# A change to a kernel

A Trainium2 kernel in raw Bass. Each change is traced through the code before it is run; then its result is given, and at the end why.

## The inputs

From the reference program:

~~~python
D_MODEL = 1024
BATCH = 1
SEQ = 256
DEPTH = 2
GRID_W = 64
CTX_LEN = 256
N_MIXERS = 2
DIFF_HEAD_DIM = 64
DIFF_HEADS = D_MODEL // (2 * DIFF_HEAD_DIM)
GQA_HEAD_DIM = 128
GQA_Q_HEADS = D_MODEL // GQA_HEAD_DIM
GQA_KV_HEADS = 2
GQA_GROUP = GQA_Q_HEADS // GQA_KV_HEADS
Q_BLOCK = 128
ROPE_THETA = 10000.0
N_GROUPS = 4
EXPERTS_PER_GROUP = 8
N_EXPERTS = N_GROUPS * EXPERTS_PER_GROUP
EXPERT_TOP_K = 2
EXPERT_HIDDEN = D_MODEL // 4
N_MOD = 6
LN_EPS = 1e-5
RMS_EPS = 1e-6
DEEPNORM_ALPHA = (2 * DEPTH) ** 0.25
DEEPNORM_BETA = (8 * DEPTH) ** -0.25
N_DIFF_LAYERS = (DEPTH + 1) // 2
N_GQA_LAYERS = DEPTH // 2
kernel_name = "hybrid_diffattn_gqa_hmoe_prefix_dit"
~~~

The reference program's inputs, by name, type and shape:

~~~text
x: float32 [1, 256, 1024]
c: float32 [1, 1024]
ctx: float32 [1, 256, 1024]
c_ctx: float32 [1024]
w_mod: float32 [2, 1024, 6144]
b_mod: float32 [2, 6144]
ln_mix_g: float32 [2, 1024]
ln_mix_b: float32 [2, 1024]
ln_ffn_g: float32 [2, 1024]
ln_ffn_b: float32 [2, 1024]
diff_w_qkv: float32 [1, 1024, 3072]
diff_w_o: float32 [1, 1024, 1024]
diff_lambda_q1: float32 [1, 64]
diff_lambda_k1: float32 [1, 64]
diff_lambda_q2: float32 [1, 64]
diff_lambda_k2: float32 [1, 64]
diff_subln_g: float32 [1, 128]
gqa_w_qkv: float32 [1, 1024, 1536]
gqa_w_o: float32 [1, 1024, 1024]
gqa_q_norm_g: float32 [1, 128]
gqa_k_norm_g: float32 [1, 128]
moe_w_group: float32 [2, 1024, 4]
moe_b_group: float32 [2, 4]
moe_w_router: float32 [2, 1024, 32]
moe_b_router: float32 [2, 32]
moe_w_gate: float32 [2, 4, 8, 1024, 256]
moe_w_up: float32 [2, 4, 8, 1024, 256]
moe_w_down: float32 [2, 4, 8, 256, 1024]
~~~

## The kernel

This version passes the check below. Parts that the changes do not touch are left out, as marked.

~~~python
from contextlib import ExitStack
import math
import numpy as np
import concourse.bass as bass
from concourse import mybir
F32 = mybir.dt.float32
I32 = mybir.dt.int32
BF16 = mybir.dt.bfloat16
ALU = mybir.AluOpType
ACT = mybir.ActivationFunctionType
AX = mybir.AxisListType.X
P = 128
D = 1024
KT = D // P
SEQ, CTX = 256, 256
DEPTH = 2
GRID_W = 64
TILES = (SEQ + CTX) // P
CTX_TILES = CTX // P
N_MOD = 6
DIFF_D = 64
GQA_D = 128
GQA_HEADS, GQA_KV = 8, 2
N_GROUPS, PER_GROUP = 4, 8
N_EXP = N_GROUPS * PER_GROUP
HID = D // 4
LN_EPS, RMS_EPS = 1e-5, 1e-6
ALPHA = (2 * DEPTH) ** 0.25
ROPE_THETA = 10000.0
CHUNK = 64
FAR = 65536
# ... lines 32 to 37 stand in the diff
C_ALL = C_MISC + 8
def constants():
    c = np.zeros((P, C_ALL), np.float32)
    c[:, C_ID:C_ID + P] = np.eye(P)
    c[:, C_TRI:C_TRI + P] = np.arange(P)[:, None] < np.arange(P)[None, :]
    for base, d in ((C_ROPE0, DIFF_D), (C_ROPE1, GQA_D)):
        n = np.arange(SEQ)
        axis_dim = d // 2
        inv = np.float32(ROPE_THETA) ** (-np.arange(0, axis_dim, 2, dtype=np.float32) / np.float32(axis_dim))
        pos = np.stack([n // GRID_W, n % GRID_W], -1).astype(np.float32)
        ang = pos[:, :, None] * inv.astype(np.float32)
        cos, sin = np.cos(ang), np.sin(ang)
        full_cos = np.stack([cos, cos], 2).reshape(SEQ, d)
        full_sin = np.stack([-sin, sin], 2).reshape(SEQ, d)
        for t in range(2):
            c[:, base + t * d:base + (t + 1) * d] = full_cos[t * P:(t + 1) * P]
# ... lines 54 to 56 left out
    c[:, C_MISC] = p
    c[:, C_MISC + 1] = FAR + p // CHUNK
    c[:, C_MISC + 2] = 4 * p
    for t in range(4):
        c[:, C_MISC + 4 + t] = 512 * t - FAR
    return c
def bc(ap, axis, n):
    shape = list(ap.shape)
    shape.insert(axis, n)
    return ap.unsqueeze(axis).broadcast_to(shape)
class Chain:
    def __init__(self, eng, sem, count):
        self.eng, self.sem, self.count = eng, sem, count
# ... lines 70 to 73 left out
class WeightStream:
# ... lines 75 to 78 left out
    def add(self, src):
        self.items.append(src)
        return len(self.items) - 1
    def load_until(self, sp, ring, last):
        while self.loaded < min(last, len(self.items)):
# ... lines 84 to 94 left out
    def level(self, n):
        return 16 * (self.first[n % UNITS] + n // UNITS + 1)
    def seal(self):
        self.first = list(self.fills)
def build(nc, a, consts, iota, out):
# ... lines 100 to 102 left out
    def lasting_sem(name):
        return ctx.enter_context(nc.semaphore(name))
    phase_sems = ExitStack()
    of_phases = []
    def sem(name):
        of_phases.append(phase_sems.enter_context(nc.semaphore(name)))
        return of_phases[-1]
# ... lines 110 to 120 left out
    cst = sb("cst", [P, C_ALL])
    cT = sb("cT", [P, KT, 2])
    small = sb("small", [P, 64])
    region = sb("region", [P, 19 * 1024])
    PS = ctx.enter_context(nc.psum_tensor("PS", [P, 8, 512], F32))
    ident = cst[:, C_ID:C_ID + P]
    tri = cst[:, C_TRI:C_TRI + P]
    table = sb("table", [1, 128], I32)
    y_dram = nc.dram_tensor("expert_rows", (4 * P * TILES, 512), F32, kind="Internal").ap()
    arrived = [lasting_sem(f"unit_arrived{i}") for i in range(UNITS)]
    unit_used = lasting_sem("unit_used")
    chain_sem = {e: lasting_sem(f"chain_{e}") for e in ("dve", "act", "pool")}
# ... lines 133 to 138 left out
    def reg(off, shape, dt=F32):
        n = int(np.prod(shape))
        v = region[:, off:off + (n if dt != BF16 else n // 2)]
        if dt != F32:
            v = v.bitcast(dt)
        if len(shape) == 1:
            return v
        names = "abcd"[:len(shape)]
        return v.rearrange(f"p ({' '.join(names)}) -> p {' '.join(names)}", **{m: s for m, s in zip(names, shape)})
    def mod_row(comp, cond, half):
        return 32 * (2 * (comp % 2) + half) + cond, comp // 2
    def spread_row(pe, bank, layer, row, third):
        sel = ident[:, row:row + 1].broadcast_to([P, P])
        return pe.matmul(PS[:, bank, :], sel, mods[:, layer, third, :], start=True, stop=True)
    def mod_units(ws, layer, third):
        return [ws.add(a["w_mod"][layer, k * P:(k + 1) * P, third * UNIT:(third + 1) * UNIT]) for k in range(KT)]
    def col_units(ws, w, c0):
        v = w.rearrange("(k p) c -> p k c", p=P)
        return [ws.add(v[:, 4 * h:4 * h + 4, c0:c0 + 512]) for h in range(2)]
# ... lines 158 to 162 left out
    def mod_third(pe, ws, units):
        for k, n in enumerate(units):
            pe.wait_ge(ws.arrived[n % UNITS], ws.level(n))
            for j in range(4):
                mm = pe.matmul(PS[32 * j:32 * j + 2, 7, :], cT[:, k, :], unit(ws, n)[:, 512 * j:512 * j + 512],
                               start=(k == 0), stop=(k == KT - 1))
# ... lines 169 to 184 left out
    s_rows = lasting_sem("norm_rows_in")
# ... lines 186 to 189 left out
    def copy_mods(act, layer, third):
        for j in range(4):
            ins = act.activation(mods[32 * j:32 * j + 2, layer, third, :], PS[32 * j:32 * j + 2, 7, :], ACT.Copy)
        return ins
    crow = reg(0, [P])
    with nc.Block() as block:
        @block.sync
        def _(sp):
            sp.dma_start(cst[:, :], consts).then_inc(s_in, 16)
# ... lines 199 to 216 left out
        def _(pe):
            pe.wait_ge(s_in, 80)
            pe.transpose(PS[:, 0, 0:16], crow[0:16, :], ident[0:16, 0:16]).then_inc(s_ct, 1)
# ... lines 220 to 222 left out
        def _(act):
            act.wait_ge(s_ct, 1)
            act.activation(cT[:, :, :].rearrange("p k c -> p c k"),
                           PS[:, 0, 0:16].rearrange("p (c k) -> p c k", c=2), ACT.Silu).then_inc(s_cs, 1)
            act.wait_ge(unit_used, KT)
# ... lines 228 to 230 left out
    def add_bias(layer, thirds, tag):
        s_b = sem(f"bias_in{tag}")
        brow = reg(0, [3, 512])
        with nc.Block() as block:
# ... lines 235 to 241 left out
            def _(dve):
                dve.wait_ge(s_b, 128)
                for j in range(4):
                    rows = mods[32 * j:32 * j + 2, layer, thirds[0]:thirds[-1] + 1, :]
                    dve.tensor_tensor(rows, rows, brow[32 * j:32 * j + 2, 0:len(thirds), :], ALU.add)
    O_HT = 0
    hT = reg(O_HT, [KT, 512])
    def modulated_columns(layer):
        modT = reg(16 * 1024, [4, P])
        modT1 = reg(16 * 1024 + 512, [4, P])
# ... lines 252 to 255 left out
        with nc.Block() as block:
            @block.tensor
            def _(pe):
                for b in range(4):
                    mm = pe.transpose(PS[:, 0, b * P:(b + 1) * P], mods[:, layer, 0, b * P:(b + 1) * P], ident)
                mm.then_inc(s_mt, 1)
                for k in range(KT):
                    if k >= 4:
                        pe.wait_ge(s_xte, k - 3)
                    for t in range(TILES):
                        mm = pe.transpose(PS[:, 1 + k % 4, t * P:(t + 1) * P], xres[:, t, k * P:(k + 1) * P], ident)
                    mm.then_inc(s_xt, 1)
            @block.vector
            def _(dve):
# ... lines 270 to 272 left out
                link(dve.tensor_scalar(modT1, modT, 1.0, None, ALU.add))
                for k in range(KT):
                    dve.wait_ge(s_xt, k + 1)
                    for cond in range(2):
                        s_col = mod_row(0, cond, k // 4)[0]
                        a_col = mod_row(1, cond, k // 4)[0]
                        ins = dve.tensor_scalar(hT[:, k, cond * 256:cond * 256 + 256],
                                                PS[:, 1 + k % 4, cond * 256:cond * 256 + 256],
                                                modT1[:, k % 4, a_col:a_col + 1], modT[:, k % 4, s_col:s_col + 1],
                                                ALU.mult, ALU.add)
                    ins.then_inc(s_xte, 1)
    qT0 = reg(4096, [4, 2, 512])
    kT0 = reg(8192, [4, 512])
    v0 = reg(10240, [TILES, 512])
    o0 = reg(12288, [TILES, D])
    pbuf = reg(16384, [2, 2, 512])
    aTb = reg(18432, [2, 512])
    def qkv0(hg):
# ... lines 291 to 305 left out
        with nc.Block() as block:
            @block.sync
            def _(sp):
                ws0.load_until(sp, ring, used[0] + 6 + 8 * sum(t is not None for t in third_of) + UNITS)
            @block.tensor
            def _(pe):
                def turn(i):
# ... lines 313 to 315 left out
                    for b in range(4):
                        mm = pe.transpose(PS[:, 4 + i % 2, b * P:(b + 1) * P], tmp[:, i % 2, b * P:(b + 1) * P], ident)
                    mm.then_inc(s_tr, 1)
                n_third = 0
                for i, (c, t) in enumerate(steps):
# ... lines 321 to 326 left out
                    for k in range(KT):
                        mm = pe.matmul(PS[:, i % 4, :], hT[:, k, t * P:(t + 1) * P], unit_cols(ws0, units, k),
                                       start=(k == 0), stop=(k == KT - 1))
# ... lines 330 to 332 left out
                    if t == TILES - 1:
                        pe.transpose(PS[:, 6, 0:P], ident, ident).then_inc(unit_used, 1)
                    if 2 <= i < 10:
                        turn(i - 2)
                    if t == TILES - 1 and third_of[c] is not None:
# ... lines 338 to 343 left out
            def _(act):
                def turn_copy(i):
# ... lines 346 to 348 left out
                    if c == 0:
                        if i == 0:
                            act.wait_ge(s_z, 1)
                        act.activation(qT0[0:64, :, 0, t * P:(t + 1) * P], bank[0:64], ACT.Copy)
                        act.activation(qT0[64:128, :, 1, t * P:(t + 1) * P], bank[64:128], ACT.Copy).then_inc(s_te, 1)
                    else:
                        act.activation(kT0[:, :, t * P:(t + 1) * P], bank, ACT.Copy).then_inc(s_te, 1)
                n_third = 0
                for i, (c, t) in enumerate(steps):
                    if not rotated[i]:
# ... lines 359 to 362 left out
                        act.activation(dst, PS[:, i % 4, :], ACT.Copy).then_inc(s_ae, 1)
                    if 2 <= i < 10:
                        turn_copy(i - 2)
                    if t == TILES - 1 and third_of[c] is not None:
# ... lines 367 to 382 left out
        used[0] += 6 + 8 * sum(t is not None for t in third_of)
    def rotate(dve, link, src, dst, tmp, d, base, t):
        cos = cst[:, base + t * d:base + (t + 1) * d]
        sin = cst[:, base + (2 + t) * d:base + (3 + t) * d]
# ... lines 387 to 393 left out
        for h in range(2):
            link(dve.tensor_tensor(t5[:, :, :, h, :], s5[:, :, :, 1 - h, :], bc(sn[:, :, h, :], 1, n), ALU.mult))
        link(dve.tensor_tensor(d3, s3, bc(cos, 1, n), ALU.mult))
        return dve.tensor_tensor(dst, dst, tmp, ALU.add)
    def attention(tag, iters, maps, q_of, k_of, v_of, keys_of, o_of, scale):
# ... lines 399 to 410 left out
        with nc.Block() as block:
            @block.tensor
            def _(pe):
# ... lines 414 to 421 left out
                def turn(i):
# ... lines 423 to 426 left out
                    for b in range(nk // P):
                        mm = pe.transpose(PS[:, 4 + i % 2, b * P:(b + 1) * P], pbuf[:, i % 2, 0, b * P:(b + 1) * P], ident)
# ... lines 429 to 446 left out
            def _(dve):
                link = dve_chain(dve)
                def maxima(i):
# ... lines 450 to 453 left out
                    link(dve.tensor_reduce(nb[:, i % 2, 0:maps], PS[:, 2 * (i % 2):2 * (i % 2) + maps, 0:nk], AX, ALU.max))
                    dve.tensor_scalar(nb[:, i % 2, 0:maps], nb[:, i % 2, 0:maps], -scale, None, ALU.mult).then_inc(s_nb, 1)
                def norm(i):
# ... lines 457 to 461 left out
                    if maps == 1:
                        dve.tensor_scalar(p0, p0, rs[:, b, 0:1], None, ALU.mult).then_inc(s_pn, 1)
                        return
                    p1 = pbuf[:, b, 1, 0:nk]
                    link(dve.tensor_scalar(p1, p1, rs[:, b, 1:2], small[:, 16:17], ALU.mult, ALU.mult))
                    dve.scalar_tensor_tensor(out=p0, in0=p0, scalar=rs[:, b, 0:1], in1=p1, op0=ALU.mult, op1=ALU.add)\
# ... lines 468 to 474 left out
            def _(act):
# ... lines 476 to 484 left out
                def turn_copy(i):
# ... lines 486 to 489 left out
                    act.activation(aTb[:, i % 2, 0:nk], PS[:, 4 + i % 2, 0:nk], ACT.Copy).then_inc(s_at, 1)
                def o_copy(i):
                    act.wait_ge(s_pv, i + 1)
                    act.activation(o_of(iters[i]), PS[:, 6 + i % 2, 0:P], ACT.Copy).then_inc(s_o, 1)
# ... lines 494 to 500 left out
    def diff_lambda():
# ... lines 502 to 505 left out
        rows = reg(18432, [4, DIFF_D])
        with nc.Block() as block:
# ... lines 508 to 514 left out
            def _(dve):
# ... lines 516 to 518 left out
                link(dve.tensor_tensor(r4[:, :, 0, :], r4[:, :, 0, :], r4[:, :, 1, :], ALU.mult))
                dve.tensor_reduce(small[:, 12:14], r4[:, :, 0, :], AX, ALU.add).then_inc(s_d, 1)
                dve.wait_ge(s_e, 1)
                link(dve.tensor_tensor(small[:, 16:17], small[:, 15:16], small[:, 14:15], ALU.subtract))
                dve.tensor_scalar(small[:, 16:17], small[:, 16:17], -init, None, ALU.add)
                dve.tensor_scalar(small[:, 21:22], small[:, 20:21], 1.0 - init, None, ALU.mult)
# ... lines 525 to 528 left out
    def turn_o(layer, tiles, o, oT):
        s_ss = sem(f"o_squares{layer}")
        s_dn = sem(f"o_scaled{layer}")
# ... lines 532 to 535 left out
        nt = len(tiles)
        ss = small[:, 24:24 + nt * 8].rearrange("p (t h) -> p t h", t=nt)
        junk = pbuf[:, 0, :, :]
        with nc.Block() as block:
# ... lines 540 to 545 left out
            def _(dve):
                link = dve_chain(dve)
                if layer == 0:
                    sqr = junk.rearrange("p a b -> p (a b)")
                    for t in range(nt):
                        link(dve.tensor_tensor(sqr, o[:, t, :], o[:, t, :], ALU.mult))
                        link(dve.tensor_reduce(ss[:, t, :], sqr.rearrange("p (h e) -> p h e", h=8), AX, ALU.add))
                    dve.tensor_scalar(ss, ss, 1.0 / P, RMS_EPS, ALU.mult, ALU.add).then_inc(s_vr, 1)
                    dve.wait_ge(s_sq, 1)
                    link(dve.reciprocal(ss, ss))
                    for t in range(nt):
                        o3 = o[:, t, :].rearrange("p (h e) -> p h e", h=8)
                        dve.tensor_tensor(o3, o3, bc(ss[:, t, :], 2, P), ALU.mult).then_inc(s_dn, 1)
                for t in range(nt):
                    for h in range(2):
# ... lines 561 to 564 left out
                        if layer == 0:
                            dve.tensor_scalar(dst, src, small[:, 21:22], None, ALU.mult).then_inc(s_te, 1)
# ... lines 567 to 569 left out
            def _(pe):
                for t in range(nt):
                    if layer == 0:
                        pe.wait_ge(s_dn, t + 1)
                    for h in range(2):
# ... lines 575 to 577 left out
                        for b in range(4):
                            mm = pe.transpose(PS[:, i % 4, b * P:(b + 1) * P],
                                              o[:, t, (4 * h + b) * P:(4 * h + b + 1) * P], ident)
                        mm.then_inc(s_tr, 1)
    def norm_tile(dve, link, y, t, stat, sem_var, sem_root, n):
        link(dve.tensor_tensor(y, y, PS[:, 0:2, :].rearrange("p a b -> p (a b)"), ALU.mult))
        link(dve.scalar_tensor_tensor(out=y, in0=xres[:, t, :], scalar=ALPHA, in1=y, op0=ALU.mult, op1=ALU.add))
        for h in range(2):
            last = dve.bn_stats(stat[:, 6 * h:6 * h + 6], y[:, 512 * h:512 * h + 512])
        link(last)
        link(dve.bn_aggr(stat[:, 12:14], stat[:, 0:12].rearrange("p (a b) -> p a b", a=2)))
        dve.tensor_scalar(stat[:, 14:15], stat[:, 13:14], LN_EPS, None, ALU.add).then_inc(sem_var, 1)
        dve.wait_ge(sem_root, n)
        link(dve.reciprocal(stat[:, 15:16], stat[:, 14:15]))
        link(dve.tensor_scalar(y, y, stat[:, 12:13], stat[:, 15:16], ALU.subtract, ALU.mult))
        link(dve.tensor_tensor(y, y, PS[:, 2:4, :].rearrange("p a b -> p (a b)"), ALU.mult))
        return dve.tensor_tensor(xres[:, t, :], y, PS[:, 4:6, :].rearrange("p a b -> p (a b)"), ALU.add)
    stat = small[:, 0:16]
    def project_o(layer, tiles, oT, units, ws):
# ... lines 597 to 601 left out
        s_dn = sem(f"ln_done{layer}")
        ybuf = reg(16384, [2, D])
        nt = len(tiles)
        with nc.Block() as block:
# ... lines 606 to 609 left out
            def _(pe):
                for comp_row in range(4):
                    mm = spread_row(pe, 2 + comp_row, layer, 32 * comp_row + 2, 0)
                for i, t in enumerate(tiles):
                    cond = int(t >= CTX_TILES)
                    for h in range(2):
# ... lines 616 to 620 left out
                        for k in range(KT):
                            mm = pe.matmul(PS[:, 6 + h, :], oT[:, k, i * P:(i + 1) * P], unit_cols(ws, units[h], k),
                                           start=(k == 0), stop=(k == KT - 1))
                        mm.then_inc(s_pr, 1)
                    if i == 0 or (t == CTX_TILES):
                        if i > 0:
                            pe.wait_ge(s_dn, i)
# ... lines 628 to 632 left out
            def _(act):
                for i in range(nt):
                    for h in range(2):
                        act.wait_ge(s_pr, 2 * i + h + 1)
                        if i >= 2:
                            act.wait_ge(s_dn, i - 1)
                        act.activation(ybuf[:, i % 2, 512 * h:512 * h + 512], PS[:, 6 + h, :], ACT.Copy).then_inc(s_pe, 1)
# ... lines 640 to 642 left out
            def _(dve):
                link = dve_chain(dve)
                for i, t in enumerate(tiles):
                    dve.wait_ge(s_pe, 2 * i + 2)
                    dve.wait_ge(s_gb, 1 if (layer == 1 or t < CTX_TILES) else 2)
                    norm_tile(dve, link, ybuf[:, i % 2, :], t, stat, s_vr, s_rt, i + 1).then_inc(s_dn, 1)
    h_tok = reg(0, [TILES, D])
    hTm = reg(4096, [KT, 512])
    wrt = reg(8192, [KT, 36])
    rbias = reg(8480, [36])
    XW = 2 * P * TILES + CHUNK
    xs = reg(9792, [KT, XW])
    sel = reg(4096, [TILES, 2 * P * TILES])
    O_L = 18496
    rank_v = reg(O_L, [TILES, N_EXP])
    place = reg(O_L + 128, [TILES, 2])
    gates = reg(O_L + 136, [TILES, 2])
    dest_b = reg(O_L + 144, [TILES, N_EXP], BF16)
# ... lines 661 to 666 stand in the diff
        s_tr = sem(f"ffn_turned{layer}")
        s_te = sem(f"ffn_turn_copied{layer}")
        s_w = sem(f"router_in{layer}")
        nt = len(tiles)
        conds = [0, 1] if layer == 0 else [1]
        with nc.Block() as block:
            @block.sync
            def _(sp):
                wr3 = wrt
                sp.dma_start(wr3[:, :, 0:N_GROUPS], a["moe_w_group"][layer].rearrange("(k p) g -> p k g", p=P)).then_inc(s_w, 16)
                sp.dma_start(wr3[:, :, N_GROUPS:36], a["moe_w_router"][layer].rearrange("(k p) g -> p k g", p=P)).then_inc(s_w, 16)
                sp.dma_start(rbias[:, 0:N_GROUPS], a["moe_b_group"][layer:layer + 1, :].broadcast_to([P, N_GROUPS])).then_inc(s_w, 16)
                sp.dma_start(rbias[:, N_GROUPS:36], a["moe_b_router"][layer:layer + 1, :].broadcast_to([P, N_EXP])).then_inc(s_w, 16)
                sp.wait_ge(s_w, 64)
            @block.tensor
            def _(pe):
# ... lines 683 to 688 left out
                for i in range(nt):
                    for h in range(2):
# ... lines 691 to 697 left out
                        for b in range(4):
                            mm = pe.transpose(PS[:, bank, b * P:(b + 1) * P], h_tok[:, i, (4 * h + b) * P:(4 * h + b + 1) * P], ident)
                        mm.then_inc(s_tr, 1)
            @block.vector
            def _(dve):
                link = dve_chain(dve)
                for i, t in enumerate(tiles):
# ... lines 705 to 708 left out
                    link(dve.scalar_tensor_tensor(out=h_tok[:, i, :], in0=scale_b, scalar=1.0, in1=xres[:, t, :],
                                                  op0=ALU.add, op1=ALU.mult))
                    dve.tensor_tensor(h_tok[:, i, :], h_tok[:, i, :], shift_b, ALU.add).then_inc(s_h, 1)
            @block.scalar
            def _(act):
                for i in range(nt):
                    for h in range(2):
# ... lines 716 to 718 left out
                        act.activation(hTm[:, 4 * h:4 * h + 4, i * P:(i + 1) * P],
                                       PS[:, bank, :].rearrange("p (b c) -> p b c", b=4), ACT.Copy).then_inc(s_te, 1)
    def moe_route(layer, tiles):
        nt = len(tiles)
# ... lines 723 to 732 left out
        def scratch(n, shape=None):
            v = region[:, 9792 + n_small[0]:9792 + n_small[0] + n]
            n_small[0] += n
            if shape is None:
# ... lines 737 to 749 left out
        on = scratch(128)
        off_b = scratch(32)
        col = scratch(8)
        thr = scratch(32)
        M, G = scratch(T_LEN), scratch(T_LEN)
        pad = scratch(T_LEN)
        tabf = scratch(128)
        dtmp = scratch(nt * 32, [nt, 32])
        iota8 = cst[:, C_IOTA:C_IOTA + 8]
        iota = cst[:, C_IOTA:C_IOTA + 512]
        pid = cst[:, C_MISC:C_MISC + 1]
        assert n_small[0] < 8704
        with nc.Block() as block:
            @block.tensor
            def _(pe):
                for t in range(nt):
                    for k in range(KT):
                        mm = pe.matmul(PS[:, 0, t * 36:(t + 1) * 36], hTm[:, k, t * P:(t + 1) * P], wrt[:, k, :],
                                       start=(k == 0), stop=(k == KT - 1))
# ... lines 769 to 782 left out
                pe.matmul(PS[0:1, 5, T_E:T_E + T_LEN], pid[0:32, :], M[0:32, :], start=True, stop=True)
                pe.matmul(PS[0:1, 5, T_OFF:T_OFF + T_LEN], col[0:32, 4:5], M[0:32, :], start=True, stop=True)
                pe.matmul(PS[0:1, 5, T_CB:T_CB + T_LEN], on[0:32, 0:1], G[0:32, :], start=True, stop=True)
                pe.matmul(PS[0:1, 5, T_N:T_N + 1], col[0:32, 1:2], on[0:32, 0:1], start=True, stop=True).then_inc(s_tb, 1)
# ... lines 787 to 791 left out
            def _(dve):
                link = dve_chain(dve)
                tt, ts = dve.tensor_tensor, dve.tensor_scalar
                def first_max(src, n, eq, best, idx, onehot):
                    link(dve.tensor_reduce(best, src, AX, ALU.max))
                    link(tt(eq, src, bc(best, 2, n), ALU.is_lt))
                    link(dve.scalar_tensor_tensor(out=eq, in0=eq, scalar=float(n), in1=bc(iota[:, 0:n], 1, nt),
                                                  op0=ALU.mult, op1=ALU.add))
                    link(dve.tensor_reduce(idx, eq, AX, ALU.min))
                    link(tt(onehot, bc(iota[:, 0:n], 1, nt), bc(idx, 2, n), ALU.is_equal))
                link(dve.memset(on, 1.0))
                dve.wait_ge(s_lg, 1)
                link(tt(lg, PS[:, 0, 0:nt * 36].rearrange("p (t c) -> p t c", t=nt), bc(rbias, 1, nt), ALU.add))
                first_max(lg[:, :, 0:4], 4, eq4, m4, g4, oh4)
                link(tt(ex[:, :, 0:4], lg[:, :, 0:4], bc(m4, 2, 4), ALU.subtract))
                link(tt(e_all, lg[:, :, 4:36].rearrange("p t (g e) -> p t g e", g=4), bc(oh4, 3, 8), ALU.mult))
                link(dve.tensor_reduce(esel, e_all.rearrange("p t g e -> p t e g"), AX, ALU.add))
                first_max(esel, 8, eq8, m8, i8, oh1)
                link(dve.scalar_tensor_tensor(out=es2, in0=oh1, scalar=-3.0e38, in1=esel, op0=ALU.mult, op1=ALU.add))
                first_max(es2, 8, eq8, m8b, i8b, oh2)
                tt(ex[:, :, 4], m8b, m8, ALU.subtract).then_inc(s_g1, 1)
                tt(E1, bc(oh4, 3, 8), bc(oh1, 2, 4), ALU.mult)
                link(tt(E2, bc(oh4, 3, 8), bc(oh2, 2, 4), ALU.mult))
                tt(E, E1, E2, ALU.add).then_inc(s_eh, 1)
                dve.wait_ge(s_g2, 1)
                link(dve.tensor_reduce(gs, ex[:, :, 0:4], AX, ALU.add))
                link(dve.reciprocal(gt, gs))
                link(ts(w1, ex[:, :, 4], 1.0, None, ALU.add))
                link(dve.reciprocal(w1, w1))
                link(tt(w1, w1, gt, ALU.mult))
                tt(gates[:, 0:nt, 0], w1, w1, ALU.max)
                tt(gates[:, 0:nt, 1], w1, ex[:, :, 4], ALU.mult)
                link(ts(dtmp, E2.rearrange("p t g e -> p t (g e)"), 2.0, cst[:, C_MISC + 2:C_MISC + 3], ALU.mult, ALU.add))
# ... lines 825 to 827 left out
                link(ts(col[0:32, 1:2], col[0:32, 0:1], 0.0, None, ALU.is_gt))
                link(ts(thr[0:32, 0:8], iota[0:32, 0:8], float(CHUNK), None, ALU.mult))
                link(ts(thr[0:32, 0:8], thr[0:32, 0:8], col[0:32, 0:1], None, ALU.is_lt))
                dve.tensor_reduce(col[0:32, 2:3], thr[0:32, 0:8], AX, ALU.add).then_inc(s_n, 1)
                link(dve.tensor_copy(rk, PS[:, 1, 0:nt * 32].rearrange("p (t e) -> p t e", t=nt)))
                E3 = E.rearrange("p t g e -> p t (g e)")
                link(dve.scalar_tensor_tensor(out=dtmp, in0=rk, scalar=1.0, in1=E3, op0=ALU.add, op1=ALU.mult))
                ts(rank_v[:, 0:nt, :], dtmp, -1.0, None, ALU.add)
                dve.wait_ge(s_pf, 1)
                link(dve.tensor_copy(off_b, PS[:, 3, 0:32]))
                link(dve.tensor_copy(col[0:32, 4:6], PS[0:32, 4, 0:2]))
                link(ts(M[0:32, :], iota[0:32, 0:T_LEN], col[0:32, 5:6], None, ALU.is_equal))
                link(ts(M[0:32, :], M[0:32, :], col[0:32, 1:2], None, ALU.mult))
                ts(G[0:32, :], iota[0:32, 0:T_LEN], col[0:32, 5:6], col[0:32, 2:3], ALU.is_gt, ALU.mult).then_inc(s_mm, 1)
                link(tt(rk, rk, bc(off_b, 1, nt), ALU.add))
                for j, Ej in enumerate((E1, E2)):
                    link(tt(dtmp, rk, Ej.rearrange("p t g e -> p t (g e)"), ALU.mult))
                    link(dve.tensor_reduce(place[:, 0:nt, j], dtmp, AX, ALU.add))
                dve.wait_ge(s_tb, 1)
                link(dve.memset(tabf[0:1, :], 0.0))
                for base in (T_E, T_OFF, T_CB):
                    link(dve.tensor_copy(tabf[0:1, base:base + T_LEN], PS[0:1, 5, base:base + T_LEN]))
                link(dve.tensor_copy(tabf[0:1, T_N:T_N + 1], PS[0:1, 5, T_N:T_N + 1]))
                link(ts(pad[0:1, :], iota[0:1, 0:T_LEN], tabf[0:1, T_N:T_N + 1], 0.0, ALU.subtract, ALU.max))
                link(tt(tabf[0:1, T_CB:T_CB + T_LEN], tabf[0:1, T_CB:T_CB + T_LEN], pad[0:1, :], ALU.add))
# ... lines 853 to 858 stand in the diff
        np_ = 2 * nt * P
        s_i = sem(f"iota_in{layer}")
        s_s = sem(f"places_onehot{layer}")
        s_x = sem(f"ordered{layer}")
        s_xe = sem(f"ordered_copied{layer}")
        io = ring[:, 0:1024]
        with nc.Block() as block:
            @block.sync
            def _(sp):
                sp.dma_start(io, iota).then_inc(s_i, 16)
                sp.wait_ge(s_i, 16)
            @block.vector
            def _(dve):
                link = dve_chain(dve)
                dve.wait_ge(s_i, 16)
                dve.memset(xs[:, :, np_:np_ + CHUNK], 0.0)
                for t in range(nt):
                    link(dve.tensor_scalar(sel[:, t, 0:np_], io[:, 0:np_], place[:, t, 0:1], None, ALU.is_equal))
                    dve.scalar_tensor_tensor(out=sel[:, t, 0:np_], in0=io[:, 0:np_], scalar=place[:, t, 1:2],
                                             in1=sel[:, t, 0:np_], op0=ALU.is_equal, op1=ALU.add).then_inc(s_s, 1)
            @block.tensor
            def _(pe):
                pe.wait_ge(s_s, nt)
                n = 0
                for k in range(KT):
# ... lines 884 to 892 left out
            def _(act):
                n = 0
                for k in range(KT):
                    for h in range(np_ // 512):
                        act.wait_ge(s_x, n + 1)
                        act.activation(xs[:, k, 512 * h:512 * h + 512], PS[:, n % 4, :], ACT.Copy).then_inc(s_xe, 1)
                        n += 1
    def moe_experts(layer, tiles):
        nt = len(tiles)
        gu_in = [sem(f"gate_up_in{layer}{u}") for u in range(XBUF)]
        dn_in = [sem(f"down_in{layer}{u}") for u in range(XBUF)]
        s_xc = sem(f"x_chunk{layer}")
        s_gu = sem(f"gate_up_done{layer}")
        s_ix = sem(f"rows_product{layer}")
        s_ir = sem(f"rows_ready{layer}")
        s_sg = sem(f"silu_done{layer}")
        s_hm = sem(f"hidden_ready{layer}")
        s_ht = sem(f"hidden_turned{layer}")
# ... lines 911 to 927 stand in the diff
        def buffers(u):
            b = 3 * UNIT * u
            gu = ring[:, b:b + 2 * UNIT].rearrange("p (w k f) -> p w k f", w=2, k=KT)
            return gu, ring[:, b + 2 * UNIT:b + 3 * UNIT].rearrange("p (k c) -> p k c", k=2)
        def entry(eng, base, r, u, hi):
            return eng.value_load(table[0:1, bass.ds(eng.snap(r * XBUF + (u + base)), 1)], min_val=0, max_val=hi)
        def rounds(eng):
            return eng.value_load(table[0:1, T_N:T_N + 1], min_val=1, max_val=N_EXP // XBUF)
        def within(value, most):
            return nc.s_assert_within(value, 0, most, skip_runtime_bounds_check_because=
                                      "an expert has as many steps as its tokens need, and its list ends in the table")
        with nc.Block() as block:
            @block.sync
            def _(sp):
                wg = a["moe_w_gate"][layer].rearrange("g e (k p) f -> p (g e) k f", p=P)
                wu = a["moe_w_up"][layer].rearrange("g e (k p) f -> p (g e) k f", p=P)
                wd = a["moe_w_down"][layer].rearrange("g e (k p) c -> p (g e) k c", p=P)
                with sp.Fori(0, rounds(sp)) as r:
# ... lines 946 to 1004 stand in the diff
                                              rank_v[:, 0:nt, bass.ds(e, 1)].broadcast_to([P, nt, CHUNK]),
                                              ALU.is_equal).then_inc(s_xc, 1)
                            dve.tensor_copy(dcol[:, :, 0:1], dest_b[:, 0:nt, bass.ds(e, 1)]).then_inc(s_xc, 1)
                            dve.wait_ge(s_ix, q + 1)
# ... lines 1009 to 1052 stand in the diff
        s_gb = sem(f"ffn_gate_spread{layer}")
        s_vr = sem(f"ffn_var{layer}")
        s_rt = sem(f"ffn_root{layer}")
        s_dn = sem(f"ffn_norm_done{layer}")
        s_out = sem(f"stored{layer}")
        yb = reg(0, [2, 2, D])
        with nc.Block() as block:
            @block.sync
            def _(sp):
                for i in range(nt):
                    if i >= 2:
                        sp.wait_ge(s_dn, i - 1)
                    src = y_dram[4 * i * P:4 * (i + 1) * P, :].rearrange("(p j) c -> p (j c)", j=4)
                    sp.dma_start(yb[:, i % 2].rearrange("p a b -> p (a b)"), src).then_inc(s_in2[i % 2], 16)
                    if i == min(1, nt - 1) and ws is not None:
                        ws.load_until(sp, ring, UNITS)
                if final:
                    for i in range(nt):
                        sp.wait_ge(s_dn, i + 1)
# ... lines 1072 to 1074 left out
            def _(pe):
                for j in range(4):
                    spread_row(pe, 2 + j, layer, 32 * j + 2, 1)
                for n, i in enumerate([0, 2] if layer == 0 else [0]):
                    if n:
                        pe.wait_ge(s_dn, i)
# ... lines 1081 to 1090 left out
            def _(dve):
                link = dve_chain(dve)
                for i, t in enumerate(tiles):
                    dve.wait_ge(s_in2[i % 2], 16 * (i // 2 + 1))
                    y0, y1 = yb[:, i % 2, 0, :], yb[:, i % 2, 1, :]
                    link(dve.tensor_scalar(y0, y0, gates[:, i, 0:1], None, ALU.mult))
                    link(dve.scalar_tensor_tensor(out=y0, in0=y1, scalar=gates[:, i, 1:2], in1=y0,
                                                  op0=ALU.mult, op1=ALU.add))
                    dve.wait_ge(s_gb, 1 if (layer == 1 or t < CTX_TILES) else 2)
                    link(norm_tile(dve, link, y0, t, stat, s_vr, s_rt, i + 1))
                    dve.memset(stat[:, 0:1], 0.0).then_inc(s_dn, 1)
    qT1 = reg(4096, [GQA_HEADS, SEQ])
    kT1 = reg(6144, [GQA_KV, 512])
    v1 = reg(7168, [TILES, 256])
    o1 = reg(12288, [2, D])
    def qkv1(ws, units):
# ... lines 1107 to 1114 left out
        tmp, tmp2, nrm = reg(16384, [2, 512]), reg(17408, [512]), reg(17920, [512])
        gain = reg(18432, [2, P])
        sqb = reg(18688, [512])
# ... lines 1118 to 1121 left out
        with nc.Block() as block:
# ... lines 1123 to 1128 left out
            def _(pe):
                def turn(i):
# ... lines 1131 to 1133 left out
                    for b in range(heads[i]):
                        mm = pe.transpose(PS[:, 4 + i % 2, b * P:(b + 1) * P], tmp[:, i % 2, b * P:(b + 1) * P], ident)
                    mm.then_inc(s_tr, 1)
                for i, (c, t) in enumerate(steps):
# ... lines 1138 to 1141 left out
                    for k in range(KT):
                        mm = pe.matmul(PS[:, i % 4, :], hT[:, k, t * P:(t + 1) * P], unit_cols(ws, units[c], k),
                                       start=(k == 0), stop=(k == KT - 1))
# ... lines 1145 to 1150 left out
            def _(act):
                def turn_copy(i):
# ... lines 1153 to 1156 left out
                    act.activation(dst, bank, ACT.Copy).then_inc(s_te, 1)
                for i, (c, t) in enumerate(steps):
                    act.wait_ge(s_mm, i + 1)
                    if c == 0:
                        act.activation(v1[:, t, :], PS[:, i % 4, 256:512], ACT.Copy)
# ... lines 1162 to 1172 left out
            def _(dve):
                link = dve_chain(dve)
                dve.wait_ge(s_g, 32)
                for i, (c, t) in enumerate(steps):
# ... lines 1177 to 1179 left out
                    link(dve.tensor_reduce(ssq[:, 0:n], sqb[:, 0:w].rearrange("p (h e) -> p h e", h=n), AX, ALU.add))
                    dve.tensor_scalar(ssq[:, 0:n], ssq[:, 0:n], 1.0 / P, RMS_EPS, ALU.mult, ALU.add).then_inc(s_vr, 1)
# ... lines 1182 to 1185 left out
                    link(dve.tensor_tensor(n3, PS[:, i % 4, 0:w].rearrange("p (h e) -> p h e", h=n), bc(ssq[:, 0:n], 2, P), ALU.mult))
# ... lines 1187 to 1190 left out
                    if not rot:
                        dve.tensor_tensor(dst.rearrange("p (h e) -> p h e", h=n), n3, g, ALU.mult).then_inc(s_ev, 1)
                        continue
                    link(dve.tensor_tensor(n3, n3, g, ALU.mult))
# ... lines 1195 to 1211 left out
    oT0 = reg(0, [KT, 512])
# ... lines 1213 to 1237 left out
    oT1 = reg(0, [KT, SEQ])
# ... lines 1239 to 1247 left out
def kernel(**inputs):
# ... lines 1249 to 1255 left out
    iota = _np.broadcast_to(_np.arange(1024, dtype=_np.float32), (128, 1024)).copy()
    for name, arr in [(n, inputs[n]) for n in _INS] + [("consts", consts), ("iota", iota)]:
# ... lines 1258 to 1261 left out
    build(nc, args, args["consts"], args["iota"], out)
    r = _run(nc, [arrays], core_ids=[0])
    return r.results[0]["out_0"]
~~~

## The check

Each version is built for the chip and then run in the instruction-level simulator with its race detector on. The run must end, and the outputs must be finite and agree with the reference within bounds. A version can fail by a data race, a semaphore race, a deadlock, NaN or inf, wrong values, a read of memory that it has not written, or a refusal by the build. The simulator fills memory that was never written with NaN and refuses most reads of bytes that still belong to an earlier tile.

## Change 1, to the kernel above

~~~diff
--- before.py
+++ after.py
@@ -32,6 +32,7 @@
 UNIT = 2048
 UNITS = 12
 XBUF = 4
+YBUF = 4
 C_ID, C_TRI, C_ROPE0, C_ROPE1 = 0, 128, 256, 256 + 256
 C_IOTA = C_ROPE1 + 512
 C_MISC = C_IOTA + 512
@@ -661,6 +662,7 @@
     T_LEN = 36
     T_E, T_OFF, T_CB = 0, T_LEN, 2 * T_LEN + XBUF - 1
     T_N = T_CB + T_LEN
+    T_ROUNDS = T_N + 1
     def moe_h(layer, tiles):
         s_sp = sem(f"ffn_spread{layer}")
         s_h = sem(f"ffn_h{layer}")
@@ -853,6 +855,13 @@
                 link(ts(thr[0:1, 0:32], iota[0:1, 0:32], float(XBUF), None, ALU.mult))
                 link(ts(thr[0:1, 0:32], thr[0:1, 0:32], tabf[0:1, T_N:T_N + 1], None, ALU.is_lt))
                 link(dve.tensor_reduce(tabf[0:1, T_N:T_N + 1], thr[0:1, 0:32], AX, ALU.add))
+                link(ts(pad[0:1, :], iota[0:1, 0:T_LEN], float(1.0 / XBUF), tabf[0:1, T_N:T_N + 1], ALU.mult, ALU.is_le))
+                link(tt(pad[0:1, :], pad[0:1, :], tabf[0:1, T_CB:T_CB + T_LEN], ALU.mult))
+                link(dve.tensor_reduce(pad[0:1, 0:1], pad[0:1, :], AX, ALU.max))
+                link(ts(thr[0:1, 0:32], iota[0:1, 0:32], float(YBUF), None, ALU.mult))
+                link(ts(thr[0:1, 0:32], thr[0:1, 0:32], pad[0:1, 0:1], None, ALU.is_lt))
+                link(dve.tensor_reduce(pad[0:1, 0:1], thr[0:1, 0:32], AX, ALU.add))
+                link(ts(tabf[0:1, T_ROUNDS:T_ROUNDS + 1], pad[0:1, 0:1], 2.0, None, ALU.max))
                 dve.tensor_copy(table[0:1, :], tabf[0:1, :])
     def moe_order(layer, tiles):
         nt = len(tiles)
@@ -911,17 +920,18 @@
         s_hc = sem(f"hiddenT_copied{layer}")
         s_dn = sem(f"down_done{layer}")
         s_y = sem(f"y_copied{layer}")
-        s_st = lasting_sem(f"y_stored{layer}")
+        s_st = [lasting_sem(f"y_stored{layer}{v}") for v in range(YBUF)]
         dv = sem(f"step_chain{layer}")
         s_fr = sem(f"y_free{layer}")
         s_tick = sem(f"store_begins{layer}")
+        s_zr = sem(f"stores_cleared{layer}")
         xc = reg(0, [KT, CHUNK])
         oneh = reg(512, [nt, CHUNK], BF16)
         dcol = reg(640, [nt, 2], BF16)
         sg, hm, hmT = reg(704, [P]), reg(832, [P]), reg(960, [P])
-        y = reg(1088, [512])
-        rowi = region[:, 1600:1601].bitcast(I32)
-        rowf = reg(1602, [1])
+        y = reg(1088, [YBUF * 512])
+        rowi = reg(1088 + YBUF * 512, [YBUF], I32)
+        rowf = reg(1088 + YBUF * 512 + YBUF, [1])
         rows_n = 4 * nt * P
         last_step = 2 * nt * P // CHUNK + N_EXP + XBUF
         iota = cst[:, C_IOTA:C_IOTA + 512]
@@ -946,59 +956,79 @@
                     for u in range(XBUF):
                         e = entry(sp, T_E, r, u, N_EXP - 1)
                         gu, dn = buffers(u)
-                        sp.wait_ge(s_dn, entry(sp, T_CB - XBUF + 1, r, u, last_step) + 1)
+                        free = sp.snap(entry(sp, T_CB - XBUF + 1, r, u, last_step) + 1)
+                        sp.wait_ge(s_gu, free)
                         sp.dma_start(gu[:, 0], wg[:, bass.ds(e, 1)].squeeze(1)).then_inc(gu_in[u], 16)
                         sp.dma_start(gu[:, 1], wu[:, bass.ds(e, 1)].squeeze(1)).then_inc(gu_in[u], 16)
+                        sp.wait_ge(s_dn, free)
                         sp.dma_start(dn, wd[:, bass.ds(e, 1)].squeeze(1)).then_inc(dn_in[u], 16)
             @block.tensor
             def _(pe):
                 for s in (s_gu, s_ht, s_dn):
                     pe.sem_inc(s, 1)
+                def rows_and_gate_up(q, gu):
+                    pe.wait_ge(s_xc, q * 3 + 3)
+                    pe.wait_ge(s_ir, q + 1)
+                    for t in range(nt):
+                        for j in range(2):
+                            mm = pe.matmul(PS[64 * j:64 * j + 64, 7, 0:2], oneh[:, t, :], dcol[:, t, :],
+                                           start=(t == 0), stop=(t == nt - 1))
+                    mm.then_inc(s_ix, 1)
+                    pe.wait_ge(s_hm, q + 1)
+                    for k in range(KT):
+                        for j in range(2):
+                            mm = pe.matmul(PS[64 * j:64 * j + 64, 0, 0:256], xc[:, k, :],
+                                           gu[:, :, k, P * j:P * j + P], start=(k == 0), stop=(k == KT - 1))
+                    mm.then_inc(s_gu, 1)
+                def down_before(q, dn):
+                    pe.wait_ge(s_hc, q)
+                    pe.wait_ge(s_y, q)
+                    for k in range(2):
+                        for j in range(2):
+                            mm = pe.matmul(PS[64 * j:64 * j + 64, 2, :], hmT[:, 64 * k:64 * k + 64],
+                                           dn[:, k, 512 * j:512 * j + 512], start=(k == 0), stop=(k == 1))
+                    mm.then_inc(s_dn, 1)
+                def turn_hidden(q):
+                    pe.wait_ge(s_hm, q + 2)
+                    pe.transpose(PS[:, 1, 0:P], hm, ident).then_inc(s_ht, 1)
                 with pe.Fori(0, rounds(pe)) as r:
+                    cb = [entry(pe, T_CB, r, u, last_step) for u in range(XBUF + 1)]
                     for u in range(XBUF):
                         gu, dn = buffers(u)
-                        first = entry(pe, T_CB, r, u, last_step)
-                        end = entry(pe, T_CB, r, u + 1, last_step)
-                        with pe.Fori(first, end) as q:
-                            pe.wait_ge(s_xc, q * 3 + 3)
-                            pe.wait_ge(s_ir, q + 1)
-                            for t in range(nt):
-                                for j in range(2):
-                                    mm = pe.matmul(PS[64 * j:64 * j + 64, 7, 0:2], oneh[:, t, :], dcol[:, t, :],
-                                                   start=(t == 0), stop=(t == nt - 1))
-                            mm.then_inc(s_ix, 1)
-                            pe.wait_ge(gu_in[u], r * 32 + 32)
-                            pe.wait_ge(s_hm, q + 1)
-                            for k in range(KT):
-                                for j in range(2):
-                                    mm = pe.matmul(PS[64 * j:64 * j + 64, 0, 0:256], xc[:, k, :],
-                                                   gu[:, :, k, P * j:P * j + P], start=(k == 0), stop=(k == KT - 1))
-                            mm.then_inc(s_gu, 1)
-                            pe.wait_ge(s_hm, q + 2)
-                            pe.transpose(PS[:, 1, 0:P], hm, ident).then_inc(s_ht, 1)
-                            pe.wait_ge(dn_in[u], r * 16 + 16)
-                            pe.wait_ge(s_hc, q + 1)
-                            pe.wait_ge(s_y, q + 1)
-                            for k in range(2):
-                                for j in range(2):
-                                    mm = pe.matmul(PS[64 * j:64 * j + 64, 2, :], hmT[:, 64 * k:64 * k + 64],
-                                                   dn[:, k, 512 * j:512 * j + 512], start=(k == 0), stop=(k == 1))
-                            mm.then_inc(s_dn, 1)
+                        _, dn_last = buffers((u - 1) % XBUF)
+                        pe.wait_ge(gu_in[u], r * 32 + 32)
+                        rows_and_gate_up(cb[u], gu)
+                        if u == 0:
+                            with pe.If(r > 0):
+                                down_before(cb[u], dn_last)
+                        else:
+                            down_before(cb[u], dn_last)
+                        turn_hidden(cb[u])
+                        pe.wait_ge(dn_in[u], r * 16 + 16)
+                        with pe.If(cb[u + 1] > cb[u] + 1):
+                            with pe.Fori(cb[u] + 1, cb[u + 1]) as q:
+                                rows_and_gate_up(q, gu)
+                                down_before(q, dn)
+                                turn_hidden(q)
+                down_before(entry(pe, T_CB, rounds(pe), 0, last_step), buffers(XBUF - 1)[1])
             @block.vector
             def _(dve):
+                dve.memset(rowi, FAR)
+                dve.memset(y, 0.0).then_inc(s_zr, 1)
+                for t in range(nt):
+                    dve.tensor_copy(dcol[:, t, 1:2], cst[:, C_MISC + 4 + t:C_MISC + 5 + t])
+                dve.wait_ge(s_zr, 1)
                 dve.sem_inc(s_ir, 1)
                 dve.sem_inc(s_hm, 1)
-                for t in range(nt):
-                    dve.tensor_copy(dcol[:, t, 1:2], cst[:, C_MISC + 4 + t:C_MISC + 5 + t])
                 with dve.Fori(0, rounds(dve)) as r:
+                    cb = [entry(dve, T_CB, r, u, last_step) for u in range(XBUF + 1)]
                     for u in range(XBUF):
                         e = entry(dve, T_E, r, u, N_EXP - 1)
                         off = entry(dve, T_OFF, r, u, 2 * nt * P - 1)
-                        first = entry(dve, T_CB, r, u, last_step)
-                        end = entry(dve, T_CB, r, u + 1, last_step)
-                        with dve.Fori(first, end) as q:
-                            slot0 = dve.snap(within((q - first) * CHUNK, nt * P - CHUNK))
+                        with dve.Fori(cb[u], cb[u + 1]) as q:
+                            slot0 = dve.snap(within((q - cb[u]) * CHUNK, nt * P - CHUNK))
                             at = dve.snap(within(off + slot0, 2 * nt * P))
+                            v = dve.snap(q % YBUF)
                             dve.wait_ge(s_gu, q + 1)
                             dve.tensor_copy(xc, xs[:, :, bass.ds(at, CHUNK)]).then_inc(s_xc, 1)
                             dve.tensor_tensor(oneh, bc(iota[:, bass.ds(slot0, CHUNK)], 1, nt),
@@ -1009,44 +1039,62 @@
                             dve.tensor_reduce(rowf, PS[:, 7, 0:2], AX, ALU.add).then_inc(dv, 1)
                             dve.wait_ge(dv, q + 1)
                             dve.wait_ge(s_fr, q + 1)
-                            dve.tensor_tensor(rowi, rowf, cst[:, C_MISC + 1:C_MISC + 2], ALU.add).then_inc(s_ir, 1)
+                            dve.tensor_tensor(rowi[:, bass.ds(v, 1)], rowf, cst[:, C_MISC + 1:C_MISC + 2], ALU.add)\
+                                .then_inc(s_ir, 1)
                             dve.wait_ge(s_sg, q + 1)
                             dve.wait_ge(s_ht, q + 1)
                             dve.tensor_tensor(hm, sg, PS[:, 0, P:2 * P], ALU.mult).then_inc(s_hm, 1)
+                dve.sem_inc(s_ir, 2 * YBUF)
             @block.scalar
             def _(act):
                 act.sem_inc(s_y, 1)
-                with act.Fori(0, rounds(act)) as r:
-                    for u in range(XBUF):
-                        first = entry(act, T_CB, r, u, last_step)
-                        end = entry(act, T_CB, r, u + 1, last_step)
-                        with act.Fori(first, end) as q:
-                            act.wait_ge(s_gu, q + 2)
-                            act.wait_ge(s_hm, q + 1)
-                            act.activation(sg, PS[:, 0, 0:P], ACT.Silu).then_inc(s_sg, 1)
-                            act.wait_ge(s_ht, q + 2)
-                            act.wait_ge(s_dn, q + 1)
-                            act.activation(hmT, PS[:, 1, 0:P], ACT.Copy).then_inc(s_hc, 1)
-                            act.wait_ge(s_dn, q + 2)
-                            act.wait_ge(s_fr, q + 1)
-                            act.activation(y, PS[:, 2, :], ACT.Copy).then_inc(s_y, 1)
+                total = entry(act, T_CB, rounds(act), 0, last_step)
+                def y_copy(v, q):
+                    act.wait_ge(s_dn, q + 1)
+                    act.wait_ge(s_fr, q)
+                    act.activation(y[:, bass.ds(v, 512)], PS[:, 2, :], ACT.Copy).then_inc(s_y, 1)
+                def hidden(q):
+                    act.wait_ge(s_gu, q + 2)
+                    act.wait_ge(s_hm, q + 1)
+                    act.activation(sg, PS[:, 0, 0:P], ACT.Silu).then_inc(s_sg, 1)
+                def turned_copy(q):
+                    act.wait_ge(s_ht, q + 2)
+                    act.activation(hmT, PS[:, 1, 0:P], ACT.Copy).then_inc(s_hc, 1)
+                act.wait_ge(s_zr, 1)
+                hidden(0)
+                turned_copy(0)
+                with act.Fori(1, total) as q:
+                    hidden(q)
+                    y_copy(act.snap((q - 1) % YBUF * 512), q)
+                    turned_copy(q)
+                y_copy(act.snap((total - 1) % YBUF * 512), total)
+                act.sem_inc(s_y, 2 * YBUF)
             @block.gpsimd
             def _(pool):
-                pool.sem_inc(s_fr, 1)
-                with pool.Fori(0, rounds(pool)) as r:
-                    for u in range(XBUF):
-                        first = entry(pool, T_CB, r, u, last_step)
-                        end = entry(pool, T_CB, r, u + 1, last_step)
-                        with pool.Fori(first, end) as q:
-                            stored, ready = pool.snap(q * 16 + 16), pool.snap(q + 2)
-                            pool.wait_ge(s_y, ready)
-                            pool.wait_ge(s_ir, ready)
-                            pool.sem_inc(s_tick, 1)
-                            pool.indirect_dma_start(y_dram[0:rows_n, :],
-                                                    bass.IndirectOffsetOnAxis(ap=rowi, axis=0), y, None,
-                                                    bounds_check=rows_n - 1, oob_is_err=False).then_inc(s_st, 16)
-                            pool.wait_ge(s_st, stored)
-                            pool.sem_inc(s_fr, 1)
+                pool.sem_inc(s_fr, YBUF)
+                def store(v, ready, done):
+                    pool.wait_ge(s_y, ready)
+                    pool.wait_ge(s_ir, ready)
+                    pool.sem_inc(s_tick, 1)
+                    pool.indirect_dma_start(y_dram[0:rows_n, :],
+                                            bass.IndirectOffsetOnAxis(ap=rowi[:, v:v + 1], axis=0),
+                                            y[:, 512 * v:512 * v + 512], None,
+                                            bounds_check=rows_n - 1, oob_is_err=False).then_inc(s_st[v], 16)
+                    if done is not None:
+                        pool.wait_ge(s_st[(v + 1) % YBUF], done)
+                        pool.sem_inc(s_fr, 1)
+                for v in range(YBUF):
+                    store(v, v + 2, 16 if v == YBUF - 1 else None)
+                n = pool.value_load(table[0:1, T_ROUNDS:T_ROUNDS + 1], min_val=2, max_val=-(-last_step // YBUF))
+                with pool.Fori(1, n) as w:
+                    for v in range(YBUF):
+                        ready = pool.snap(w * YBUF + (v + 2))
+                        done = pool.snap(w * 16 + (16 if v == YBUF - 1 else 0))
+                        store(v, ready, done)
+                last = pool.snap(n * 16)
+                for v in range(1, YBUF):
+                    pool.wait_ge(s_st[v], last)
+                    pool.sem_inc(s_fr, 1)
     def moe_combine(layer, tiles, ws, final):
         nt = len(tiles)
         s_in2 = [sem(f"rows_back{layer}{b}") for b in range(2)]
~~~

### Trace

1. The hunks in order.
- `YBUF = 4` and `T_ROUNDS = T_N + 1`: T_CB = 75, T_N = 111, T_ROUNDS = 112, in a table of 128.
- Routing: seven links through `pad` and `thr` into `tabf[T_ROUNDS]`.
- `s_st` becomes four lasting semaphores, `s_zr` is new, `y` is [4*512] at 1088, `rowi` is at 3136 and `rowf` at 3140.
- Sync: gate/up loads wait on `s_gu`, down loads on `s_dn`.
- PE: the down product of step q-1 moves after gate/up of step q (banks 7, 0, 2, 1).
- Vector: memsets, `rowi` by slot, closing `sem_inc(s_ir, 2 * YBUF)`.
- Scalar: one flat loop, y copy one step late, closing `sem_inc(s_y, 2 * YBUF)`.
- Pool: unrolled waves of four stores, three left in flight.

2. Table values. Does `T_ROUNDS` hold ceil(total/4)? `T_N` already holds rounds R. The mask i/4 <= R keeps CB[0..4R]. CB rises, so the max is CB[4R] = total. Counting 4i < total over 32 columns gives ceil(total/4). Layer 0 total stays under 52, so at most 13, equal to `max_val`. Layer 1 gives at most 11. The floor is 2. `tabf` was cleared by `memset(tabf[0:1, :], 0.0)`. The largest index, 75+32 = 107, lies inside. This closes.

3. Space. `y` ends at column 3136, `rowi` at 3140, `rowf` at 3141. `xs` starts at 9792 and `rank_v` at 18496. `h_tok` at 0 belongs to an earlier block. No overlap shows.

4. PE, step 0. Starting counts: s_gu = s_ht = s_dn = 1, s_ir = s_hm = 1, s_y = 1, s_fr = 4. Vector passes s_gu>=1 and brings s_xc to 3. PE passes s_ir>=1, s_ix becomes 1, s_hm>=1 holds, s_gu becomes 2. `If(r > 0)` skips the down product. Scalar `hidden(0)` needs s_gu>=2 and s_hm>=1, so s_sg becomes 1. Vector writes `hm`, s_hm = 2. `turn_hidden(0)` makes s_ht = 2 and `turned_copy(0)` makes s_hc = 1.

5. Step 1. Gate/up sets s_gu = 3. `down_before(1)` needs s_hc>=1 and s_y>=1 and sets s_dn = 2. `y_copy(0, 1)` needs s_dn>=2 and s_fr>=1 and sets s_y = 2. Can `hmT` be overwritten while being read? `turned_copy(1)` follows `wait_ge(s_dn, q + 1)` in `y_copy`. Bank 1 is rewritten only after `wait_ge(s_hc, q)`, and bank 2 only after `wait_ge(s_y, q)`. Bank 0 and `sg` are guarded by s_hm>=q+1.

6. Step 4, where slots first wrap. Vector reaches s_fr>=5 after s_ix = 5. Store 3 needs s_y>=5. PE can run gate/up(4) because s_ir = 5 came from step 3, then `down_before(4)` sets s_dn = 5. Scalar needs only s_fr>=4 and sets s_y = 5. Store 3 issues, slot 0 reaches 16, s_fr becomes 5. There is no cycle. A value s_fr = 4+k means stores 0..k-1 are done, and a write to slot q%4 asks q+1, hence store q-4 is done.

7. Last step. `down_before(total)` uses buffer 3, the last expert's. Its `dn_in[3]` wait preceded it. Each expert has at least one step, since `pad` adds one for every filler. Every first step outside the inner loop is therefore real.

8. Weights. For r = 1, u = 0 the loader reads CB[1]+1. s_gu at that value means gate/up of expert 0's last step is over, and s_dn at that value means its down product is. That product runs in expert 1's first step, whose weights were queued earlier. No deadlock.

9. Surplus stores. With total = 30, n = 8 gives 32 stores, so slots 2 and 3 are sent again. Store 30 reuses slot 2, whose store 26 passed the wait before s_fr advanced in `store`. It rewrites equal values. It needs s_y>=32 while the copies give 31, so the closing increments supply the rest.

10. Does a closing increment open an earlier store? The last activation in `y_copy(..., total)` carries `.then_inc(s_y, 1)`, and `act.sem_inc(s_y, 2 * YBUF)` follows with no wait. The Trainium skill's PSUM page says a semaphore-only instruction waits for earlier ones to be dispatched, not completed. With s_y = total and the copy in flight, the increment makes total+8. Store total-1 asks total+1 and passes, so the DMA may read slot (total-1)%4 while ScalarE writes it. `dve.sem_inc(s_ir, 2 * YBUF)` likewise has no wait for the last `rowi` write's own increment, though waits on s_sg and s_ht and the `hm` product lie between. At the start `wait_ge(s_zr, 1)` guards this, at the end nothing does.

11. Stores in flight together. Formerly each scatter was followed by its `wait_ge(s_st, stored)`. Now stores 0..3 go out before slot 0 is awaited, all with destination `y_dram[0:rows_n, :]`. Are their rows disjoint? For real steps each assignment has its own rows. Filler experts have no column in M, so T_E and T_OFF are 0, and each filler step redoes expert 0's first chunk. With two fillers and expert 0 used, two neighbouring stores name the same rows with different semaphores and no wait between them. The DMA page of the Trainium skill says nothing orders DMAs across engines. The values are equal, but the accesses are unordered. A detector that takes the whole destination range would object from store 1 on. How many experts stay empty is not visible.

12. Operands. GpSimd touches only SBUF and DRAM, and `rowi[:, v:v+1]` is [P,1] int32. The memset of FAR in int32 is plain. The range of `(total - 1) % YBUF` in the builder cannot be read here.

13. Weighing. Pipeline counts, weights and table close. Beside the closing `s_ir` increment, two orderings stay open: concurrent scatters into one DRAM range, met first, and the closing `s_y` increment that can release the last store early. Both would most likely be reported as unordered accesses to the same bytes. Correct values without a report remain possible if the simulator orders a bare increment behind the activation and follows actual rows that never coincide. The forecast is a data race, held with moderate confidence.

Verdict before the run: it fails with a data race (chance of passing: 45 in 100).

### Result

The version failed with a semaphore race.

~~~text
SemaphoreRace: Pool (I-4434) waits for semaphore $209 y_copied0 >= 36, which can be met by Activation (I-4361) (incremented it to 36) and also by Activation (I-4362) (incremented it to 44): on hardware the wait may pass after either.
~~~

## Trying a fix

Step 10 found it: total is 35, Activation I-4361 is the last `y_copy` (to 36), and I-4362 the closing `sem_inc(s_y, 2 * YBUF)` (to 44). Each closing increment, the `s_ir` one included, must wait until its own semaphore reaches total+1.

~~~diff
--- before.py
+++ after.py
@@ -1045,4 +1045,5 @@
                             dve.wait_ge(s_ht, q + 1)
                             dve.tensor_tensor(hm, sg, PS[:, 0, P:2 * P], ALU.mult).then_inc(s_hm, 1)
+                dve.wait_ge(s_ir, entry(dve, T_CB, rounds(dve), 0, last_step) + 1)
                 dve.sem_inc(s_ir, 2 * YBUF)
             @block.scalar
@@ -1069,4 +1070,5 @@
                     turned_copy(q)
                 y_copy(act.snap((total - 1) % YBUF * 512), total)
+                act.wait_ge(s_y, total + 1)
                 act.sem_inc(s_y, 2 * YBUF)
             @block.gpsimd
~~~

Both semaphores start at 1 and gain one per step, so total+1 is reached without the closing increments, which then follow every increment that Pool's earlier waits count. Neither wait needs surplus stores, so no cycle arises. The vector engine's table read has the form already used by the tensor engine. The remaining risk is step 11: neighbouring filler steps may scatter to the same rows, perhaps in layer 1, which this failure may have hidden. Chance of passing: 77 in 100.

The patched version passed the check.

The run bears out step 10: the report is gone and no second fault shows. It does not test the `s_ir` line alone, and the patched version was not run on a chip. The patch cures the fault and keeps the change whole. In the cause "must wait until its own semaphore reaches total+1" is too strong: a closing increment that waited for `s_tick` to reach total would be safe too, since `pool.sem_inc(s_tick, 1)` comes after both of Pool's waits in each `store`.

## Why change 1 failed

For a wait for at least a count, an increment that it did not count is safe once ordered after that wait or after the increments it counted; the closing increment had neither order. On a chip the scatter could read slot 2 of `y` before the copy finishes; how often is not run. Before the change there was no closing increment, and `pool` issued one store per step.

The trace in hindsight. Step 10 found the exact pair and the right count: "With s_y = total and the copy in flight, the increment makes total+8", against a store that asks total+1. Step 13 then went wrong. It filed this under unordered accesses to the same bytes, although two increments that can each meet one wait, with no order between them, make a semaphore race.

Step 10 also played down the vector engine's closing increment because waits on `s_sg` and `s_ht` lie between. For the last step those lead back to the tensor engine's `wait_ge(s_ir, q + 1)`, which counts only the `rowi` writes of earlier steps. They do not order the last write's own increment.

Step 13 also ranked step 11 first, on the assumption that stores in flight together would be reported. That second suspicion stands unchanged in the patched version: `store` still waits only for the slot after it, so up to three stores stay outstanding after each such wait, and the check passed. Step 11's conditional, that a detector taking the whole destination range "would object from store 1 on", is not refuted by this; the pass shows only that this detector reported nothing for these stores. Whether neighbouring filler steps occur with these inputs is not visible, and whether their rewriting equal rows matters on a chip is not run.

The class could be read beforehand from step 10's arithmetic, which holds whatever the total is. A fault traced to two named increments deserved to outrank a guess about the detector's ranges.

To carry over. When a change adds a bare `sem_inc` after the last engine instruction that increments the same semaphore, check for a wait on that instruction's own count in between. If an earlier waiter's value can be met by either increment, and nothing orders the bare one after that wait or after the increments it counts, forecast a semaphore race.
